# A change to a kernel

A Trainium2 kernel in Tile for eight cores. Each change is traced through the code before it is run; then its result is given, and at the end why.

## The inputs

From the reference program:

~~~python
D_MODEL = 1024
BATCH = 1
SEQ = 1024
DEPTH = 2
N_MIXERS = 2
N_GLA = (DEPTH + 1) // 2
N_DIFF = DEPTH // 2
GLA_HEADS = 4
GLA_DK = D_MODEL // 2
GLA_DV = D_MODEL
GLA_HK = GLA_DK // GLA_HEADS
GLA_HV = GLA_DV // GLA_HEADS
GLA_GATE_RANK = 16
GLA_TAU = 16.0
GLA_CHUNK = 64
DIFF_HEADS = 8
DIFF_HEAD_DIM = D_MODEL // (2 * DIFF_HEADS)
Q_BLOCK = 128
D_FF = -(-8 * D_MODEL // (3 * 256)) * 256
NORM_EPS = 1e-6
SUBLN_EPS = 1e-5
kernel_name = "hybrid_gla_diffattn_swiglu"
_drawn_inputs = setup_float32
def setup_float32(seed: int = 0) -> dict:
    key = jax.random.key(0)
    ks = jax.random.split(key, 20)
    D = D_MODEL
    def w(k, shape, fan_in):
        return jax.random.normal(k, shape, jnp.float32) * fan_in ** -0.5
    def gain(k, shape):
        return 1.0 + 0.02 * jax.random.normal(k, shape, jnp.float32)
    gla_in_w = 2 * GLA_DK + 2 * GLA_DV
    return {
        "x": jax.random.normal(ks[0], (BATCH, SEQ, D), jnp.float32),
        "gla_w_in": w(ks[1], (N_GLA, D, gla_in_w), D),
        "gla_w_gate_a": w(ks[2], (N_GLA, D, GLA_GATE_RANK), D),
        "gla_w_gate_b": w(ks[3], (N_GLA, GLA_GATE_RANK, GLA_DK), GLA_GATE_RANK),
        "gla_b_gate": 0.1 * jax.random.normal(ks[4], (N_GLA, GLA_DK), jnp.float32),
        "gla_norm": gain(ks[5], (N_GLA, GLA_HV)),
        "gla_w_out": w(ks[6], (N_GLA, GLA_DV, D), GLA_DV),
        "diff_w_in": w(ks[7], (N_DIFF, D, 3 * D), D),
        "diff_lam_q1": 0.1 * jax.random.normal(ks[8], (N_DIFF, DIFF_HEAD_DIM), jnp.float32),
        "diff_lam_k1": 0.1 * jax.random.normal(ks[9], (N_DIFF, DIFF_HEAD_DIM), jnp.float32),
        "diff_lam_q2": 0.1 * jax.random.normal(ks[10], (N_DIFF, DIFF_HEAD_DIM), jnp.float32),
        "diff_lam_k2": 0.1 * jax.random.normal(ks[11], (N_DIFF, DIFF_HEAD_DIM), jnp.float32),
        "diff_norm": gain(ks[12], (N_DIFF, 2 * DIFF_HEAD_DIM)),
        "diff_w_out": w(ks[13], (N_DIFF, D, D), D),
        "norm_mixer": gain(ks[14], (DEPTH, D)),
        "norm_ffn": gain(ks[15], (DEPTH, D)),
        "ffn_w_in": w(ks[16], (DEPTH, D, 2 * D_FF), D),
        "ffn_w_out": w(ks[17], (DEPTH, D_FF, D), D_FF),
        "norm_final": gain(ks[18], (D,)),
    }
def setup_float32(seed=0):
    import zlib
    import numpy as np
    out = dict(_drawn_inputs(seed))
    spreads = {}
    factors = {'gla_norm': 3.797,
     'diff_lam_k1': 8.0,
     'diff_lam_q2': 8.0,
     'diff_norm': 6.419,
     'norm_ffn': 2.761,
     'norm_final': 2.902}
    for name, (base, spread) in spreads.items():
        noise = np.random.default_rng([zlib.crc32(name.encode()), seed]).standard_normal(out[name].shape)
        drawn = base * np.exp(spread * noise) if base else spread * noise
        out[name] = __import__('jax').numpy.asarray(drawn.astype(out[name].dtype))
    for name, factor in factors.items():
        out[name] = (out[name] * factor).astype(out[name].dtype)
    return out
def setup_inputs():
    return {k: jnp.asarray(v).astype(jnp.bfloat16) for k, v in setup_float32(0).items()}
~~~

## The kernel

This version passes the check below. Parts that the changes do not touch are left out, as marked.

~~~python
import math
import ml_dtypes
import numpy as np
from concourse import bass, mybir
from concourse.libnrt import ArmIdentity
from concourse.masks import make_identity
from concourse.replica_groups import get_dma_mask_from_physical
BF = mybir.dt.bfloat16
F32 = mybir.dt.float32
ACT = mybir.ActivationFunctionType
ALU = mybir.AluOpType
AX = mybir.AxisListType
GROUPS = [list(range(8))]
LAMBDA_INIT = 0.8 - 0.6 * math.exp(-0.3)
F0 = 256
F1 = 96
def input_shard_spec():
    return {"x": (None, "core_a", None)}
def kernel(tc, ins, outs):
    nc = tc.nc
    out = outs[0]
    pid = nc.sync.partition_id()
    from contextlib import ExitStack
    with ExitStack() as ctx:
# ... lines 25 to 33 left out
        def psum_layout(**bufs):
            pstack.close()
            for nme, n in bufs.items():
                mm[nme] = pstack.enter_context(tc.psum_pool(name=f"ps_{nme}", bufs=n, reuse_waits="tile"))
        def bank(dt=F32, shape=None):
            return mm["bank"].tile(shape or [128, 512], dt, name="bank", tag="bank")
        psum_layout(bank=7)
        wsrc = cpool.tile([128, 512], BF, name="wsrc")
        nc.vector.memset(wsrc[:], 0.5)
        def warm(n):
            ps = bank()
            for i in range(n):
                nc.tensor.matmul(ps[:], lhsT=wsrc[:, 0:128], rhs=wsrc[:], start=(i == 0), stop=(i == n - 1))
# ... lines 47 to 57 left out
        cstb = cpool.tile([128, 512], BF, name="cstb")
        xh = wpool.tile([128, 4, 1024], BF, name="xh")
        xd = ins["x"][0].rearrange("(t p) c -> p t c", p=128)
        xraw = cpool.tile([128, 1024], BF, name="xraw")
        cols = [slice(256 * p, 256 * p + 256) for p in range(4)]
        nc.scalar.dma_start(out=xh[:, :, cols[0]], in_=xd[:, :, cols[0]])
        nc.sync.dma_start(out=xraw[:], in_=ins["x"][0][bass.ds((pid % 4) * 128, 128), :])
        vrow = cpool.tile([16, 128], BF, name="vrow")
        nc.scalar.dma_start(out=vrow[:], in_=ins["norm_mixer"].rearrange("a (k p) -> (a k) p", p=128))
        cst = cpool.tile([128, 128], F32, name="cst")
        ident_f = cst[:, 0:128]
        eyeb = cpool.tile([128, 128], BF, name="eyeb")
# ... lines 70 to 74 left out
        def sync_load(out, in_, gate=None):
            ld = nc.sync.dma_start(out=out, in_=in_)
            if gate is not None:
                tc.add_manual_dep(
                    ld.ins,
                    gate.ins.name,
                    mybir.DependencyInfo(mybir.DependencyClass.Sync, mybir.DependencyReason.DATA),
                    reason="weights queue behind the exchange",
                )
            return ld
        nc.scalar.dma_start(out=xh[:, :, cols[1]], in_=xd[:, :, cols[1]])
        for p in range(2, 4):
            nc.sync.dma_start(out=xh[:, :, cols[p]], in_=xd[:, :, cols[p]])
        NM = 16
        NV = 20
        vrow2 = cpool.tile([NV, 128], BF, name="vrow2")
        half = pid // 4
        head = pid % 4
        gw = ins["gla_w_in"][0].rearrange("(k p) c -> p k c", p=128)
        wga = wpool.tile([128, 8, 16], BF, name="wga")
        nc.scalar.dma_start(out=wga[:], in_=ins["gla_w_gate_a"][0].rearrange("(k p) c -> p k c", p=128))
        wk = wpool.tile([128, 8, 128], BF, name="wk")
        nc.sync.dma_start(out=wk[:], in_=gw[:, :, bass.ds(head * 128 + 512, 128)])
        flag = cpool.tile([128, 2], F32, name="flag")
        nc.sync.dma_start(out=flag[:], in_=flag_d[bass.ds(pid, 1)].rearrange("o p f -> (o p) f"))
        nc.sync.dma_start(out=vrow2[19:20, :], in_=ins["gla_b_gate"][:, bass.ds(head * 128, 128)])
        wb = wpool.tile([16, 128], BF, name="wb")
        nc.sync.dma_start(out=wb[:], in_=ins["gla_w_gate_b"][0][:, bass.ds(head * 128, 128)])
        nc.sync.dma_start(out=vrow2[0:16, :], in_=ins["norm_ffn"].rearrange("a (k p) -> (a k) p", p=128))
        nc.sync.dma_start(out=vrow2[16:17, :], in_=ins["diff_norm"][:, :])
        nc.sync.dma_start(out=vrow2[17:19, :], in_=ins["gla_norm"].rearrange("a (k p) -> (a k) p", p=128))
        wq = wpool.tile([128, 8, 128], BF, name="wq")
        wv = wpool.tile([128, 8, 256], BF, name="wv")
        wr = wpool.tile([128, 8, 256], BF, name="wr")
        wo_gla = wpool.tile([128, 8, 1024], BF, name="wo_gla", tag="womix")
        dw = ins["diff_w_in"][0].rearrange("(k p) c -> p k c", p=128)
        wdq = wpool.tile([128, 8, 128], BF, name="wdq")
        wdk = wpool.tile([128, 8, 128], BF, name="wdk")
        wdv = wpool.tile([128, 8, 128], BF, name="wdv")
        lam_in = cpool.tile([128, 4, 64], BF, name="lam_in")
        gfin = cpool.tile([128, 1024], BF, name="gfin")
        def load_ffn_in(layer, gate):
            w = ins["ffn_w_in"][layer].rearrange("(k p) c -> p k c", p=128)
            w0 = wpool.tile([128, 8, 2, F0], BF, name=f"fin0_{layer}", tag="fin0")
            w1 = wpool.tile([128, 8, 2, F1], BF, name=f"fin1_{layer}", tag="fin1")
            for u in range(2):
                sync_load(w0[:, :, u, :], w[:, :, bass.ds(pid * 352 + u * 2816, F0)], gate)
            for u in range(2):
                sync_load(w1[:, :, u, :], w[:, :, bass.ds(pid * 352 + u * 2816 + F0, F1)], gate)
            return w0, w1
        def load_ffn_out(layer, t, parts, gate):
            w = ins["ffn_w_out"][layer]
            for r in parts:
                if r < 8:
                    sync_load(
                        t[:, 2 * r : 2 * r + 2, :],
                        w[r * 352 : r * 352 + F0, :].rearrange("(t p) c -> p t c", p=128),
                        gate,
                    )
                    continue
                k = r - 8
                p = 0
                while p < 128:
                    flat = k * 128 + p
                    rr, c = divmod(flat, F1)
                    n = min(F1 - c, 128 - p)
                    row = rr * 352 + F0 + c
                    sync_load(t[p : p + n, 16 + k, :], w[row : row + n, :], gate)
                    p += n
        ones_f = cpool.tile([128, 128], F32, name="ones_f")
        nc.vector.memset(ones_f[:], 1.0)
        mhalf = cpool.tile([128, 8], F32, name="mhalf")
        nc.vector.memset(mhalf[:], -0.5)
        vcol = cpool.tile([128, NM + NV], F32, name="vcol")
        vps = bank(BF, shape=[128, NM])
        dnorm = cpool.tile([128, 1], F32, name="dnorm")
        nbg = cpool.tile([128, 1], F32, name="nbg")
        def more_vectors():
            vps = ptp.tile([128, NV], BF, name="vps2", tag="tp")
            nc.tensor.transpose(vps[:], vrow2[:], ident[0:NV, 0:NV])
            return vps
        def spread_vectors(vps):
            nc.vector.tensor_copy(vcol[:, NM : NM + NV], vps[:])
            nc.vector.tensor_scalar(nbg[:], vcol[:, 35:36], -1.0, None, ALU.mult)
            nc.vector.tensor_scalar(dnorm[:], vcol[:, 32:33], 1.0 - LAMBDA_INIT, None, ALU.mult)
        def rsqrt(out_ap, in_ap, n, eps):
            nc.gpsimd.tensor_scalar(out_ap, in_ap, 1.0 / n, eps, ALU.mult, ALU.add)
            nc.gpsimd.tensor_tensor(out_ap, out_ap, mhalf[:, 0 : out_ap.shape[-1]], ALU.pow)
        class Gather:
            pass
        phys = {a.logical: a.pa for a in (ArmIdentity(k, n=128) for k in range(128))}
        class Peers:
            def __init__(self, arm):
                self.arm = arm
                self.rank = arm.logical % 8
                self.base = arm.logical - self.rank
            def engines(self, src, dst):
                return get_dma_mask_from_physical(phys[self.base + src].phys, phys[self.base + dst].phys)
            def send(self, cc, out_ap, in_ap, sem, dst, local=None):
                cc.remote_dma(
                    out_ap,
                    in_ap,
                    remote_sem=sem,
                    local_sem=local,
                    pid=phys[self.base + dst].pnc,
                    routing_id=self.arm.pa.rid,
                    dma_engine_mask=self.engines(self.rank, dst),
                )
            def inc(self, srcs):
                return sum(self.engines(r, self.rank).bit_count() for r in srcs)
            def sent(self, dsts):
                return sum(self.engines(self.rank, r).bit_count() for r in dsts)
            def group(self):
                g = self.rank - self.rank % 4
                return range(g, g + 4)
        def each_core():
            for arm in tc.SwitchCoreId(engines=[mybir.EngineType.Pool], n=128):
                yield Peers(arm)
        def norm_gather(idx, pieces, produce, finish, gcol, with_rows, mid=None, early=None):
# ... lines 194 to 197 left out
            ss = apool.tile([128, np_], F32, name=f"ss{idx}", tag="ss")
            junk = apool.tile([128, 512], BF, name=f"sqj{idx}", tag="sqj")
            xt = apool.tile([128, 8 * 8 * 128], BF, name=f"xt{idx}", tag="xt")
# ... lines 201 to 205 left out
            pay = apool.tile([128, npay], F32, name=f"pay{idx}", tag="pay")
            pall = apool.tile([128, 8, npay], F32, name=f"pall{idx}", tag="pall")
# ... lines 208 to 213 left out
            ) as cc:
                produce(0, 0)
                produce(0, 1)
                for h, (k0, n) in enumerate(zip(starts, pieces)):
# ... lines 218 to 224 left out
                    tp = ptp.tile([128, n, 128], BF, name=f"tp{idx}_{h}", tag="tp")
# ... lines 226 to 230 left out
                    mine = apool.tile([128, n, 128], BF, name=f"mine{idx}_{h}", tag=f"mine{h}")
# ... lines 232 to 246 left out
                g.piece_trigger = cc.last_trigger
                if mid is not None:
                    mid(g)
                tot = apool.tile([128, 1], F32, name=f"tot{idx}", tag="tot")
# ... lines 251 to 253 left out
                if with_rows:
                    diag = apool.tile([128, 128], F32, name=f"diag{idx}", tag="diag")
                    nc.vector.tensor_scalar(diag[:], ident_f, rcol, None, ALU.mult)
                    rp = ptp.tile([128, 128], F32, name=f"rp{idx}", tag="tp")
                    nc.tensor.matmul(rp[:], lhsT=ones_f[:], rhs=diag[:], start=True, stop=True)
# ... lines 259 to 262 left out
                cc.wait_inc(cc.sems[np_], inc, acquire=[pall[:]])
            g.trigger = cc.last_trigger
            g.pall = pall
            g.own = rcol
            g.rcol = lambda t: pall[:, t, npay - 1 : npay]
            g.rows = lambda a, b: pall[:, a:b, 0:128]
            return g
        gstack = ExitStack()
        gpool = gstack.enter_context(tc.sbuf_pool(name="gla", bufs=1))
        rmask = gpool.tile([128, 4, 128], BF, name="rmask")
        Ko = gpool.tile([128, 4, 128], BF, name="Ko")
        A = gpool.tile([128, 4, 128], BF, name="A")
        nc.gpsimd.memset(rmask[:], 1.0)
        nc.gpsimd.memset(rmask[:, :, 0:1], 0.0)
        nc.gpsimd.memset(Ko[:, :, 64:128], 0.0)
        nc.gpsimd.memset(A[:, :, 0:64], 0.0)
        spj = gpool.tile([128, 1], F32, name="spj")
        nc.scalar.activation(spj[:], mhalf[:, 0:1], ACT.Square)
        xT = gpool.tile([128, 8, 4, 128], BF, name="xT")
        tok = lambda k, t: xT[:, k, t, :]
        mov = lambda k: xT[:, k]
        pay0 = gpool.tile([128, 1], F32, name="pay0")
        pall0 = gpool.tile([128, 8, 1], F32, name="pall0")
        tot0 = gpool.tile([128, 1], F32, name="tot0")
        sq0 = gpool.tile([128, 1024], BF, name="sq0")
        with tc.collective(replica_groups=GROUPS, shared_outs=[pall0[:]], sems=1) as cc:
            nc.scalar.activation(sq0[:], xraw[:], ACT.Square, accum_out=tot0[:])
            nc.scalar.activation(spj[:], mhalf[:, 0:1], ACT.Softplus)
            nc.gpsimd.tensor_scalar(pay0[:], tot0[:], 1.0 / 1024, 1e-6, ALU.mult, ALU.add)
            paid = nc.gpsimd.tensor_tensor(pay0[:], pay0[:], mhalf[:, 0:1], ALU.pow)
            inc = cc.remote_dma_broadcast_einops(
                pall0[:], pay0[:], remote_sem=cc.sems[0], repeat="R p f -> S p R f"
            )
            cc.wait_inc(cc.sems[0], inc, acquire=[pall0[:]])
            begun = cc.last_trigger
        for p in range(4):
            tp = bank(BF, shape=[128, 2, 4, 128])
            for kk in range(2):
                k = 2 * p + kk
                for t in range(4):
                    nc.tensor.transpose(tp[:, kk, t, :], xh[:, t, k * 128 : k * 128 + 128], ident)
            if p == 0:
                nc.tensor.transpose(vps[:], vrow[:], ident[0:NM, 0:NM])
                nc.vector.tensor_copy(vcol[:, 0:NM], vps[:])
            for kk in range(2):
                k = 2 * p + kk
                if p > 1 and kk == 1:
                    nc.scalar.activation(xT[:, k], tp[:, kk], ACT.Copy, scale=vcol[:, k : k + 1])
                else:
                    nc.vector.tensor_scalar(xT[:, k], tp[:, kk], vcol[:, k : k + 1], None, ALU.mult)
            if p < 3:
                warm(1)
        sync_load(wv[:], gw[:, :, bass.ds(head * 256 + 1024, 256)], paid)
        sync_load(wq[:], gw[:, :, bass.ds(head * 128, 128)], begun)
        sync_load(wr[:], gw[:, :, bass.ds(head * 256 + 2048, 256)], begun)
        sync_load(cstb[:, 128:512], cstb_d[:, 128:512], begun)
        sync_load(cst[:], cst_d[:, :], begun)
        for j in range(2):
            sync_load(
                wo_gla[:, 4 * j : 4 * j + 4, :],
                ins["gla_w_out"][0][j * 512 : j * 512 + 512, :].rearrange("(k p) c -> p k c", p=128),
                begun,
            )
        fout = wpool.tile([128, 22, 1024], BF, name="fout_0", tag="fout")
        def fview(t):
            return t[:].rearrange("p c l -> p (c l)")
        S16 = 1.0 / 16.0
        BIG = 1e36
        Sin = gpool.tile([128, 256], BF, name="Sin")
        scc = ctx.enter_context(ExitStack())
        oTm = apool.tile([128, 4, 256], BF, name="oTm", tag="oT")
        ssr = apool.tile([128, 4], F32, name="ssr")
        cc = scc.enter_context(tc.collective(replica_groups=GROUPS, shared_outs=[Sin[:], oTm[:], ssr[:]], sems=4))
        zp = bank(shape=[128, 4, 16])
        kp = bank(shape=[128, 4, 128])
        def project(ps, w, ks_):
            for k in ks_:
                nc.tensor.matmul(ps[:], lhsT=w[:, k, :], rhs=mov(k), start=(k == 0), stop=(k == 7))
        vv = more_vectors()
        for k in range(8):
            for t in range(4):
                nc.tensor.matmul(
                    zp[:, t, :], lhsT=tok(k, t), rhs=wga[:, k, :], start=(k == 0 and t == 0), stop=(k == 7 and t == 3)
                )
        project(kp, wk, range(4))
        rl = gpool.tile([128, 4, 1], F32, name="rl")
        rhi = gpool.tile([128, 4, 1], F32, name="rhi")
        nc.vector.tensor_scalar(rhi[:], pall0[:, 4:8], flag[:, 0:1], None, ALU.mult)
        nc.vector.scalar_tensor_tensor(rl[:], pall0[:, 0:4], flag[:, 1:2], rhi[:], ALU.mult, ALU.add)
        zb = gpool.tile([128, 4, 16], BF, name="zb")
        nc.vector.tensor_tensor(zb[:], zp[:], rl[:].broadcast_to([128, 4, 16]), ALU.mult)
        spread_vectors(vv)
        r2 = gpool.tile([128, 4], F32, name="r2")
        nc.gpsimd.tensor_tensor(r2[:], rl[:, :, 0], rl[:, :, 0], ALU.mult)
        epsr = apool.tile([128, 1], F32, name="epsr")
        nc.gpsimd.tensor_tensor(epsr[:], pay0[:], pay0[:], ALU.mult)
        zps = ptp.tile([16, 4, 128], BF, name="zps", tag="tp")
        for t in range(4):
            nc.tensor.transpose(zps[:, t, :], zb[:, t, :], ident)
        zT = gpool.tile([16, 4, 128], BF, name="zT")
        nc.vector.tensor_copy(zT[:], zps[:])
        vz = gpool.tile([128, 4, 256], BF, name="vz")
        vps = [bank(shape=[128, 2, 256]) for _ in range(2)]
        def value(t, ks_=range(8)):
            for k in ks_:
                nc.tensor.matmul(vps[t // 2][:, t % 2, :], lhsT=tok(k, t), rhs=wv[:, k, :], start=(k == 0), stop=(k == 7))
        up = bank()
        nc.tensor.matmul(up[:], lhsT=wb[:], rhs=fview(zT), start=True, stop=True)
        project(kp, wk, range(4, 8))
        value(0)
        value(1)
        value(2)
        value(3)
        u = gpool.tile([128, 4, 128], F32, name="u")
        nc.scalar.activation(fview(u), up[:], ACT.Softplus, scale=-1.0, bias=nbg[:])
        nc.scalar.activation(spj[:], mhalf[:, 0:1], ACT.Exp)
        C = gpool.tile([128, 4, 128], F32, name="C")
        C4 = C[:].rearrange("p c (b l) -> p c b l", b=2)
        Do = gpool.tile([128, 4, 64], F32, name="Do")
        D = gpool.tile([128, 4, 2, 64], F32, name="D")
        bC = gpool.tile([128, 4, 1], F32, name="bC")
        for h in range(2):
            cs = slice(2 * h, 2 * h + 2)
            flat = slice(256 * h, 256 * h + 256)
            nc.vector.tensor_tensor_scan(fview(C)[:, flat], fview(rmask)[:, flat], fview(u)[:, flat], 0.0, ALU.mult, ALU.add)
            nc.vector.tensor_scalar(bC[:, cs], C[:, cs, 127:128], -S16, None, ALU.mult)
        nc.gpsimd.tensor_tensor(D[:], C4, C4[:, :, :, 31:32].broadcast_to([128, 4, 2, 64]), ALU.subtract)
        nc.gpsimd.tensor_tensor(Do[:], C4[:, :, 0, :], C4[:, :, 1, 31:32].broadcast_to([128, 4, 64]), ALU.subtract)
        bf = lambda nme, shape: gpool.tile(shape, BF, name=nme)
        Eq, Ed, Ekd, Ek = (bf(n, [128, 4, 128]) for n in ("Eq", "Ed", "Ekd", "Ek"))
        Qe, Qp, Qd, Kd, Ke, KeT = (bf(n, [128, 4, 128]) for n in ("Qe", "Qp", "Qd", "Kd", "Ke", "KeT"))
        Eo = bf("Eo", [128, 4, 64])
        dec = gpool.tile([128, 4, 1], F32, name="dec")
        Dh = D[:].rearrange("p c b l -> p (c b l)")
        P = gpool.tile([128, 4], F32, name="P")
        for t in range(2):
            nc.vector.tensor_scalar(vz[:, t, :], vps[0][:, t, :], r2[:, t : t + 1], None, ALU.mult)
        for c in range(4):
            nc.scalar.activation(Ek[:, c, :], C[:, c, :], ACT.Exp, scale=S16, bias=bC[:, c, :])
        for h in range(2):
            cs = slice(2 * h, 2 * h + 2)
            nc.vector.tensor_tensor(Ke[:, cs], Ek[:, cs], kp[:, cs], ALU.mult)
        nc.scalar.activation(dec[:], bC[:], ACT.Exp)
        nc.scalar.activation(fview(Ekd), Dh, ACT.Exp, scale=S16)
        for t in range(2, 4):
            nc.scalar.activation(vz[:, t, :], vps[1][:, t - 2, :], ACT.Copy, scale=r2[:, t : t + 1])
        ktp = ptp.tile([128, 4, 128], BF, name="ktp", tag="tp")
        for c in range(4):
            nc.tensor.transpose(ktp[:, c, :], Ke[:, c, :], ident)
        nc.vector.tensor_copy(KeT[:], ktp[:])
        nc.vector.scalar_tensor_tensor(Kd[:], Ekd[:], BIG, kp[:], ALU.min, ALU.mult)
        qp = bank(shape=[128, 4, 128])
        project(qp, wq, range(2))
        nc.gpsimd.tensor_copy(P[:, 0:1], flag[:, 0:1])
        for c in range(1, 4):
            nc.gpsimd.tensor_tensor(P[:, c : c + 1], P[:, c - 1 : c], dec[:, c - 1, :], ALU.mult)
        S = gpool.tile([128, 2, 256], F32, name="S")
        Sb = bf("Sb", [128, 3, 256])
        Sout = bf("Sout", [128, 256])
        kv = [bank(shape=[128, 2, 256]) for _ in range(2)]
        for c in range(4):
            nc.tensor.matmul(kv[c // 2][:, c % 2, :], lhsT=KeT[:, c, :], rhs=vz[:, c, :], start=True, stop=True)
        nc.scalar.activation(S[:, 0, :], kv[0][:, 0, :], ACT.Copy)
        nc.vector.scalar_tensor_tensor(S[:, 0, :], S[:, 0, :], dec[:, 1, :], kv[0][:, 1, :], ALU.mult, ALU.add)
        nc.vector.scalar_tensor_tensor(S[:, 1, :], S[:, 0, :], dec[:, 2, :], kv[1][:, 0, :], ALU.mult, ALU.add)
        gone = nc.vector.scalar_tensor_tensor(Sout[:], S[:, 1, :], dec[:, 3, :], kv[1][:, 1, :], ALU.mult, ALU.add)
        for peer in each_core():
            peer.send(cc, Sin[:], Sout[:], cc.sems[0], peer.rank ^ 4)
            cc.wait_inc(cc.sems[0], peer.inc([peer.rank ^ 4]), acquire=[Sin[:]])
        fin = load_ffn_in(0, gone)
        project(qp, wq, range(2, 8))
        nc.scalar.activation(Eo[:], Do[:], ACT.Exp, scale=S16)
        nc.scalar.activation(fview(Ed), Dh, ACT.Exp, scale=-S16)
        nc.scalar.activation(Eq[:], C[:], ACT.Exp, scale=-S16)
        nc.vector.tensor_tensor(Ko[:, :, 0:64], Eo[:], kp[:, :, 0:64], ALU.mult)
        nc.vector.scalar_tensor_tensor(Qd[:], Ed[:], BIG, qp[:], ALU.min, ALU.mult)
        nc.vector.tensor_tensor(Qe[:], Eq[:], qp[:], ALU.mult)
        nc.scalar.activation(spj[:], mhalf[:, 0:1], ACT.Silu)
        nc.scalar.activation(Sb[:, 0, :], kv[0][:, 0, :], ACT.Copy)
        for c in range(2):
            nc.scalar.activation(Sb[:, c + 1, :], S[:, c, :], ACT.Copy)
        sr = bf("sr", [128, 4, 256])
        rps = {}
        def gate(c):
            rps[c] = rps[0] if c == 1 else bank(shape=[128, 2, 256])
            for k in range(8):
                nc.tensor.matmul(rps[c][:, c % 2, :], lhsT=tok(k, c), rhs=wr[:, k, :], start=(k == 0), stop=(k == 7))
        def gate_out(c):
            nc.scalar.activation(sr[:, c, :], rps[c][:, c % 2, :], ACT.Silu, scale=rl[:, c, :])
        gate(0)
        pd = bank(shape=[128, 4, 128])
        for c in range(4):
# ... lines 455 to 467 left out
        for c in range(4):
            nc.scalar.activation(Qp[:, c, :], Qe[:, c, :], ACT.Copy, scale=P[:, c : c + 1])
        nc.vector.reciprocal(epsr[:], epsr[:])
        nc.vector.tensor_scalar(epsr[:], epsr[:], 128e-6, None, ALU.mult)
        gate(1)
        gate_out(0)
        gate_out(1)
        po = [bank(shape=[128, 2, 256]) for _ in range(2)]
        for c in range(4):
            ps = po[c // 2][:, c % 2, :]
            nc.tensor.matmul(ps, lhsT=A[:, c, :], rhs=vz[:, c, :], start=(c % 2 == 0), stop=False)
            if c:
                nc.tensor.matmul(ps, lhsT=Qe[:, c, :], rhs=Sb[:, c - 1, :], start=False, stop=False)
        og = bf("og", [128, 4, 256])
        sq = bf("sq", [128, 256])
        ssg = gpool.tile([128, 4], F32, name="ssg")
        for c in range(4):
            nc.tensor.matmul(
                po[c // 2][:, c % 2, :], lhsT=Qp[:, c, :], rhs=Sin[:], start=False, stop=(c % 2 == 1)
            )
        gate(2)
        gate(3)
        for c in range(4):
            nc.scalar.activation(sq[:], po[c // 2][:, c % 2, :], ACT.Square, accum_out=ssg[:, c : c + 1])
        nc.vector.tensor_tensor(og[:, 0:2, :], po[0][:], sr[:, 0:2, :], ALU.mult)
        for c in range(2, 4):
            gate_out(c)
            oged = nc.vector.tensor_tensor(og[:, c, :], po[1][:, c - 2, :], sr[:, c, :], ALU.mult)
        warm(11)
        for peer in each_core():
# ... lines 498 to 502 left out
            inc = peer.inc(peer.group())
            cc.wait_inc(cc.sems[2], inc, acquire=[ssr[:]])
            cc.wait_inc(cc.sems[1], inc, acquire=[oTm[:]])
            cc.wait_inc(cc.sems[3], 2 * peer.sent(peer.group()), acquire_for_writing=[og[:], ssg[:]])
        scc.close()
        gstack.close()
        load_ffn_out(0, fout, range(3), oged)
        rh = apool.tile([128, 4], F32, name="rh")
        nc.gpsimd.tensor_scalar(rh[:], ssr[:], 1.0 / 256, epsr[:], ALU.mult, ALU.add)
        for h in range(2):
            sl = slice(2 * h, 2 * h + 2)
            nc.gpsimd.tensor_tensor(rh[:, sl], rh[:, sl], mhalf[:, 0:2], ALU.pow)
        dgs = []
        for h in range(2):
            dg = apool.tile([128, 2, 128], BF, name=f"dg{h}", tag="dg", bufs=2)
            nc.vector.tensor_scalar(dg[:, 0, :], ident, rh[:, 2 * h : 2 * h + 1], None, ALU.mult)
            nc.scalar.activation(dg[:, 1, :], ident, ACT.Copy, scale=rh[:, 2 * h + 1 : 2 * h + 2])
            dgs.append(dg)
        oT = []
        for h in range(2):
# ... lines 523 to 528 left out
            oT.append([apool.tile([128, 2, 128], BF, name=f"oTg{h}{j}") for j in range(2)])
            nc.vector.tensor_scalar(oT[h][0][:], ps[:, 0], vcol[:, 33:34], None, ALU.mult)
            nc.scalar.activation(oT[h][1][:], ps[:, 1], ACT.Copy, scale=vcol[:, 34:35])
        x = cpool.tile([128, 1024], F32, name="xres")
        xb = apool.tile([128, 1024], BF, name="xb")
        class Out:
            def __init__(self, prev, pieces):
                self.prev = prev
                self.pieces = pieces
                ends = [128 * sum(pieces[: i + 1]) for i in range(len(pieces))]
                self.sl = [slice(e - 128 * n, e) for e, n in zip(ends, pieces)]
                self.acc = {}
            def bank(self, p):
                if p not in self.acc:
                    self.acc[p] = bank(shape=[128, 128 * self.pieces[p]])
                return self.acc[p]
            def finish(self, p, want_b=True):
                sl = self.sl[p]
                def after():
                    nc.vector.tensor_tensor(x[:, sl], self.acc[p][:], self.prev[:, sl], ALU.add)
                if want_b:
                    nc.vector.tensor_tensor(xb[:, sl], self.acc[p][:], self.prev[:, sl], ALU.add)
                return xb[:, sl], after
        class GlaOut(Out):
            def produce(self, p, part):
                for r in range(4 * part, 4 * part + 4):
                    nc.tensor.matmul(
                        self.bank(p)[:],
                        lhsT=oT[r // 4][r % 2][:, r // 2 % 2, :],
                        rhs=wo_gla[:, r, self.sl[p]],
                        start=(r == 0),
                        stop=(r == 7),
                    )
        class FfnStart:
            def __init__(self, w0):
                self.w0 = w0
            def __call__(self, g):
                self.pss = {t: bank(shape=[128, 2, F0]) for t in range(5)}
                for t in range(5):
                    for k in g.ks[0]:
                        nc.tensor.matmul(
                            self.pss[t][:], lhsT=g.tok(k, t), rhs=self.w0[:, k], start=(k == 0), stop=(k == 7)
                        )
        def ffn(layer, hg, fin, begun, fout, extra, pieces, loads):
            w0, w1 = fin
            hid = [
                apool.tile([128, 8, F0], BF, name=f"hid0_{layer}", tag="hid0"),
                apool.tile([128, 8, F1], BF, name=f"hid1_{layer}", tag="hid1"),
            ]
            rec = [
                apool.tile([128, 8, F0], BF, name=f"rec0_{layer}", tag="rec0"),
                apool.tile([128, 8, F1], BF, name=f"rec1_{layer}", tag="rec1"),
# ... lines 581 to 583 left out
            def turn(gi):
# ... lines 585 to 587 left out
                dst = apool.tile([128, n, 128], BF, name=f"hT{layer}_{gi}", tag=f"hT{gi}")
# ... lines 589 to 597 left out
            for g, (w, F) in enumerate(((w0, F0), (w1, F1))):
                for ts in (range(5), range(5, 8)):
# ... lines 600 to 609 left out
                    for t in ts:
                        sg = apool.tile([128, F], BF, name=f"sg{layer}_{g}_{t}", tag=f"sg{g}", bufs=3)
# ... lines 612 to 615 left out
                    if g == 0 and ts[0] == 0:
                        extra()
                    if g == 1 and ts[0] == 0:
                        turn(0)
                        turn(1)
# ... lines 621 to 626 left out
            class FfnOut(Out):
                def mms(self, p, ts):
                    for t in ts:
                        nc.tensor.matmul(
                            self.bank(p)[:],
                            lhsT=hT[t],
                            rhs=fout[:, t, self.sl[p]],
                            start=(t == 0),
                            stop=(t == 21),
                        )
                def produce(self, p, part):
                    if p == 0 and part == 0:
                        self.mms(0, range(16))
                        self.mms(1, range(16))
                        turn(2)
                        turn(3)
                    lo = 16 if p < 2 else 0
                    if p > 0:
                        self.mms(p, range(lo, lo + 4) if part == 0 else range(lo + 4, 22))
                    elif part == 0:
                        self.mms(p, range(lo, 22))
            return FfnOut(x, pieces)
        go = GlaOut(xraw, [1, 2, 2, 3])
        begun = FfnStart(fin[0])
        h1 = norm_gather(1, go.pieces, go.produce, go.finish, 16, False, early=begun)
        dstack = ExitStack()
        dpool = dstack.enter_context(tc.sbuf_pool(name="diff", bufs=1, reuse_waits="tile"))
        qa = [dpool.tile([128, 1024], BF, name=f"qa{a}") for a in range(2)]
        ka = [dpool.tile([128, 1024], BF, name=f"ka{a}") for a in range(2)]
        MROW = (64, 0)
        vx = dpool.tile([128, 8, 129], BF, name="vx")
        mxp = [dpool.tile([128, 8, 128], BF, name=f"mxp{a}") for a in range(2)]
        def clear():
            for a in range(2):
                lo = slice(64, 128) if a == 0 else slice(0, 64)
                nc.gpsimd.memset(qa[a][lo, :], 0.0)
                nc.gpsimd.memset(ka[a][lo, :], 0.0)
                nc.gpsimd.memset(ka[a][MROW[a] : MROW[a] + 1, :], -1.0)
                nc.gpsimd.memset(mxp[a][:], 0.0)
            nc.gpsimd.memset(vx[:, :, 128:129], 1.0)
        load_ffn_out(0, fout, range(3, 8), h1.trigger)
        def diff_loads(g, trigger):
            if g == 0:
                load_ffn_out(0, fout, range(8, 14), trigger)
                return
            sync_load(wdk[:], dw[:, :, bass.ds(pid * 128 + 1024, 128)], trigger)
            sync_load(wdq[:], dw[:, :, bass.ds(pid * 128, 128)], trigger)
            sync_load(wdv[:], dw[:, :, bass.ds(pid * 128 + 2048, 128)], trigger)
            for i, nme in enumerate(["diff_lam_q1", "diff_lam_k1", "diff_lam_q2", "diff_lam_k2"]):
                sync_load(lam_in[:, i, :], ins[nme][:, :].broadcast_to([128, 64]), trigger)
        ff = ffn(0, h1, fin, begun, fout, clear, [2, 2, 2, 2], diff_loads)
        tok4 = lambda ap: ap.rearrange("p (c l) -> p c l", l=128)
        kb = [bank() for _ in range(2)]
        qb = [bank() for _ in range(2)]
        def qk_part(h, piece):
            for w, bs, hh in ((wdk, kb, 0), (wdq, qb, 0), (wdk, kb, 1), (wdq, qb, 1)):
                for k in h.ks[piece]:
                    nc.tensor.matmul(bs[hh][:], lhsT=w[:, k, :], rhs=h.mov(k, hh), start=(k == 0), stop=(k == 7))
        def attn_mid(h):
            for piece in range(2):
                qk_part(h, piece)
        h2 = norm_gather(2, ff.pieces, ff.produce, ff.finish, 8, True, attn_mid)
        qk_part(h2, 2)
        qk_part(h2, 3)
        wo_diff = wpool.tile([128, 8, 1024], BF, name="wo_diff", tag="womix")
        for j in range(2):
            sync_load(
                wo_diff[:, 4 * j : 4 * j + 4, :],
                ins["diff_w_out"][0][j * 512 : j * 512 + 512, :].rearrange("(k p) c -> p k c", p=128),
                h2.trigger,
            )
        fin = load_ffn_in(1, h2.trigger)
        fout = wpool.tile([128, 22, 1024], BF, name="fout_1", tag="fout")
        load_ffn_out(1, fout, range(14), h2.trigger)
        sync_load(gfin[:], ins["norm_final"].rearrange("(o d) -> o d", o=1).broadcast_to([128, 1024]), h2.trigger)
        lprod = cpool.tile([128, 2, 64], F32, name="lprod")
        nc.vector.tensor_tensor(lprod[:], lam_in[:, 0::2, :], lam_in[:, 1::2, :], ALU.mult)
        lsum = cpool.tile([128, 2], F32, name="lsum")
        nc.vector.reduce_sum(lsum[:], lprod[:], axis=AX.X)
        lexp = cpool.tile([128, 2], F32, name="lexp")
        nc.scalar.activation(lexp[:], lsum[:], ACT.Exp)
        neglam = cpool.tile([128, 1], F32, name="neglam")
# ... lines 709 to 711 left out
        def evac(hh):
            for dst, bs in ((ka, kb), (qa, qb)):
                for a in range(2):
                    pr = slice(64 * a, 64 * a + 64)
                    nc.vector.tensor_tensor(
                        tok4(dst[a][pr, hh * 512 : hh * 512 + 512]),
                        tok4(bs[hh][pr, :]),
                        h2.pall[pr, 4 * hh : 4 * hh + 4, 0:128],
                        ALU.mult,
                    )
        def best(i, a):
            ps = mm["wide"].tile([128, 8, 128], F32, name="wide", tag="wide")
# ... lines 724 to 736 left out
        def rows(i):
            ps = ptp.tile([128, 2, 128], F32, name="mrow", tag="tp")
            for a in range(2):
                nc.tensor.matmul(ps[:, a, :], lhsT=mxp[a][:, i, :], rhs=ident, start=True, stop=True)
            for a in range(2):
                mr = MROW[a]
                nc.scalar.activation(qa[a][mr : mr + 1, i * 128 : i * 128 + 128], ps[mr : mr + 1, a, :], ACT.Copy)
        PT = [dpool.tile([128, 36 * 128], BF, name=f"PT{a}") for a in range(2)]
        offs = [i * (i + 1) // 2 * 128 for i in range(8)]
# ... lines 746 to 763 left out
        od = dpool.tile([128, 8, 128], F32, name="od")
        ORDER = [1, 3, 5, 7, 6, 4, 2, 0]
        GRP = ((0, 4), (4, 6), (6, 8))
        ssd = [dpool.tile([128, b - a], F32, name=f"ssd{a}") for a, b in GRP]
        rsd = dpool.tile([128, 8, 2], F32, name="rsd")
        odT = dpool.tile([128, 8, 128], BF, name="odT")
        pos = {}
        def ssq(n):
            g = 0 if n < 4 else n // 2 - 1
            return ssd[g][:, n - GRP[g][0] : n - GRP[g][0] + 1]
        def values(n):
# ... lines 775 to 782 left out
            if n < 5:
                pos[n] = dpool.tile([128, 2, 129], F32, name=f"pos{n}", tag="pos", bufs=3)
# ... lines 785 to 787 left out
        def recip(n):
            nc.vector.reciprocal(rsd[:, n, :], pos[n][:, :, 128])
        def weigh(n):
            o1 = dpool.tile([128, 128], F32, name=f"o1_{n}", tag="o1", bufs=3)
            eng = nc.gpsimd if n < 5 else nc.vector
            eng.tensor_scalar(o1[:], pos[n][:, 1, 0:128], rsd[:, n, 1:2], neglam[:], ALU.mult, ALU.mult)
            return o1
        def combine(n, o1):
            nc.vector.scalar_tensor_tensor(
                od[:, n, :], pos[n][:, 0, 0:128], rsd[:, n, 0:1], o1[:], ALU.mult, ALU.add
            )
        def square(n):
            sqd = dpool.tile([128, 128], F32, name=f"sqd{n}", tag="sqd", bufs=2)
            nc.vector.scalar_tensor_tensor(
                sqd[:], od[:, n, :], 1.0, od[:, n, :], ALU.mult, ALU.mult, accum_out=ssq(n)
            )
        def subroot(g):
            rsqrt(ssd[g][:], ssd[g][:], 128, 1e-5)
        def subnorm(g):
            lo, hi = GRP[g]
            idx = sorted(range(lo, hi), key=lambda n: ORDER[n])
            otp = ptp.tile([128, 4, 128], BF, name="otp", tag="tp")
            for m, n in enumerate(idx):
                ob = dpool.tile([128, 128], BF, name=f"ob{n}", tag="ob", bufs=3)
# ... lines 812 to 818 left out
        def project_v(c0):
            ps = bank(shape=[128, 4, 128])
            for j in range(4):
                for k in range(8):
                    nc.tensor.matmul(
                        ps[:, j, :], lhsT=h2.tok(k, c0 + j), rhs=wdv[:, k, :], start=(k == 0), stop=(k == 7)
                    )
            for j in range(4):
                nc.scalar.activation(vx[:, c0 + j, 0:128], ps[:, j, :], ACT.Copy, scale=h2.rcol(c0 + j))
# ... lines 828 to 879 left out
        oT2 = apool.tile([128, 8, 128], BF, name="oT2", tag="oT")
# ... lines 881 to 887 left out
            def produce(self, p, part):
                for r in range(4 * part, 4 * part + 4):
                    nc.tensor.matmul(
                        self.bank(p)[:],
                        lhsT=oT2[:, r, :],
                        rhs=wo_diff[:, r, self.sl[p]],
                        start=(r == 0),
                        stop=(r == 7),
                    )
        do = DiffOut(x, [1, 2, 2, 3])
        begun = FfnStart(fin[0])
        h3 = norm_gather(3, do.pieces, do.produce, do.finish, 24, False, early=begun)
        ff = ffn(1, h3, fin, begun, fout, lambda: None, [2, 2, 3, 1], lambda g, trigger: None)
        fss = apool.tile([128, 4], F32, name="fss")
        fj = apool.tile([128, 512], BF, name="fj", tag="sqj")
        ypool = ctx.enter_context(tc.sbuf_pool(name="y", bufs=1, reuse_waits="tile"))
        xg = ypool.tile([128, 1024], F32, name="xg")
        y = [ypool.tile([128, 256], BF, name=f"y{h}") for h in range(4)]
        yall = [ypool.tile([128, 8, 256], BF, name=f"yall{h}") for h in range(4)]
        with tc.collective(replica_groups=GROUPS, shared_outs=[t[:] for t in yall], sems=4) as cc:
# ... lines 908 to 916 left out
            ftot = apool.tile([128, 1], F32, name="ftot")
# ... lines 918 to 935 left out
~~~

## The check

Each version is built for the chip and then run in the instruction-level simulator with its race detector on. The run must end, and the outputs must be finite and agree with the reference within bounds. A version can fail by a data race, a semaphore race, a deadlock, NaN or inf, wrong values, a read of memory that it has not written, or a refusal by the build. The simulator fills memory that was never written with NaN and refuses most reads of bytes that still belong to an earlier tile. Tile gives a tile its slot at its first write; tiles of one tag take their slots in the order in which the code first writes them, while other ready work may be reordered; a deadlock over slots is found when the kernel is built.

## Change 1, to the kernel above

~~~diff
--- before.py
+++ after.py
@@ -92,9 +92,9 @@
         head = pid % 4
         gw = ins["gla_w_in"][0].rearrange("(k p) c -> p k c", p=128)
         wga = wpool.tile([128, 8, 16], BF, name="wga")
-        nc.scalar.dma_start(out=wga[:], in_=ins["gla_w_gate_a"][0].rearrange("(k p) c -> p k c", p=128))
+        nc.sync.dma_start(out=wga[:], in_=ins["gla_w_gate_a"][0].rearrange("(k p) c -> p k c", p=128))
         wk = wpool.tile([128, 8, 128], BF, name="wk")
-        nc.sync.dma_start(out=wk[:], in_=gw[:, :, bass.ds(head * 128 + 512, 128)])
+        nc.sync.dma_start(out=wk[:, 0:4], in_=gw[:, 0:4, bass.ds(head * 128 + 512, 128)])
         flag = cpool.tile([128, 2], F32, name="flag")
         nc.sync.dma_start(out=flag[:], in_=flag_d[bass.ds(pid, 1)].rearrange("o p f -> (o p) f"))
         nc.sync.dma_start(out=vrow2[19:20, :], in_=ins["gla_b_gate"][:, bass.ds(head * 128, 128)])
@@ -119,9 +119,10 @@
             w1 = wpool.tile([128, 8, 2, F1], BF, name=f"fin1_{layer}", tag="fin1")
             for u in range(2):
                 sync_load(w0[:, :, u, :], w[:, :, bass.ds(pid * 352 + u * 2816, F0)], gate)
-            for u in range(2):
-                sync_load(w1[:, :, u, :], w[:, :, bass.ds(pid * 352 + u * 2816 + F0, F1)], gate)
-            return w0, w1
+            def rest(gate):
+                for u in range(2):
+                    sync_load(w1[:, :, u, :], w[:, :, bass.ds(pid * 352 + u * 2816 + F0, F1)], gate)
+            return (w0, w1), rest
         def load_ffn_out(layer, t, parts, gate):
             w = ins["ffn_w_out"][layer]
             for r in parts:
@@ -286,10 +287,9 @@
         tot0 = gpool.tile([128, 1], F32, name="tot0")
         sq0 = gpool.tile([128, 1024], BF, name="sq0")
         with tc.collective(replica_groups=GROUPS, shared_outs=[pall0[:]], sems=1) as cc:
-            nc.scalar.activation(sq0[:], xraw[:], ACT.Square, accum_out=tot0[:])
-            nc.scalar.activation(spj[:], mhalf[:, 0:1], ACT.Softplus)
+            squared = nc.scalar.activation(sq0[:], xraw[:], ACT.Square, accum_out=tot0[:])
             nc.gpsimd.tensor_scalar(pay0[:], tot0[:], 1.0 / 1024, 1e-6, ALU.mult, ALU.add)
-            paid = nc.gpsimd.tensor_tensor(pay0[:], pay0[:], mhalf[:, 0:1], ALU.pow)
+            nc.gpsimd.tensor_tensor(pay0[:], pay0[:], mhalf[:, 0:1], ALU.pow)
             inc = cc.remote_dma_broadcast_einops(
                 pall0[:], pay0[:], remote_sem=cc.sems[0], repeat="R p f -> S p R f"
             )
@@ -306,23 +306,27 @@
                 nc.vector.tensor_copy(vcol[:, 0:NM], vps[:])
             for kk in range(2):
                 k = 2 * p + kk
-                if p > 1 and kk == 1:
+                if p > 0 and kk == 1:
                     nc.scalar.activation(xT[:, k], tp[:, kk], ACT.Copy, scale=vcol[:, k : k + 1])
                 else:
                     nc.vector.tensor_scalar(xT[:, k], tp[:, kk], vcol[:, k : k + 1], None, ALU.mult)
             if p < 3:
                 warm(1)
-        sync_load(wv[:], gw[:, :, bass.ds(head * 256 + 1024, 256)], paid)
+        nc.scalar.activation(spj[:], mhalf[:, 0:1], ACT.Softplus)
+        sync_load(wk[:, 4:8], gw[:, 4:8, bass.ds(head * 128 + 512, 128)], squared)
+        sync_load(wv[:], gw[:, :, bass.ds(head * 256 + 1024, 256)], squared)
         sync_load(wq[:], gw[:, :, bass.ds(head * 128, 128)], begun)
         sync_load(wr[:], gw[:, :, bass.ds(head * 256 + 2048, 256)], begun)
         sync_load(cstb[:, 128:512], cstb_d[:, 128:512], begun)
         sync_load(cst[:], cst_d[:, :], begun)
-        for j in range(2):
-            sync_load(
-                wo_gla[:, 4 * j : 4 * j + 4, :],
-                ins["gla_w_out"][0][j * 512 : j * 512 + 512, :].rearrange("(k p) c -> p k c", p=128),
-                begun,
-            )
+        def load_wo(parts, gate):
+            for j in parts:
+                sync_load(
+                    wo_gla[:, 2 * j : 2 * j + 2, :],
+                    ins["gla_w_out"][0][j * 256 : j * 256 + 256, :].rearrange("(k p) c -> p k c", p=128),
+                    gate,
+                )
+        load_wo(range(3), begun)
         fout = wpool.tile([128, 22, 1024], BF, name="fout_0", tag="fout")
         def fview(t):
             return t[:].rearrange("p c l -> p (c l)")
@@ -338,20 +342,18 @@
         def project(ps, w, ks_):
             for k in ks_:
                 nc.tensor.matmul(ps[:], lhsT=w[:, k, :], rhs=mov(k), start=(k == 0), stop=(k == 7))
-        vv = more_vectors()
         for k in range(8):
             for t in range(4):
                 nc.tensor.matmul(
                     zp[:, t, :], lhsT=tok(k, t), rhs=wga[:, k, :], start=(k == 0 and t == 0), stop=(k == 7 and t == 3)
                 )
-        project(kp, wk, range(4))
+        project(kp, wk, range(2))
         rl = gpool.tile([128, 4, 1], F32, name="rl")
         rhi = gpool.tile([128, 4, 1], F32, name="rhi")
         nc.vector.tensor_scalar(rhi[:], pall0[:, 4:8], flag[:, 0:1], None, ALU.mult)
         nc.vector.scalar_tensor_tensor(rl[:], pall0[:, 0:4], flag[:, 1:2], rhi[:], ALU.mult, ALU.add)
         zb = gpool.tile([128, 4, 16], BF, name="zb")
         nc.vector.tensor_tensor(zb[:], zp[:], rl[:].broadcast_to([128, 4, 16]), ALU.mult)
-        spread_vectors(vv)
         r2 = gpool.tile([128, 4], F32, name="r2")
         nc.gpsimd.tensor_tensor(r2[:], rl[:, :, 0], rl[:, :, 0], ALU.mult)
         epsr = apool.tile([128, 1], F32, name="epsr")
@@ -361,6 +363,8 @@
             nc.tensor.transpose(zps[:, t, :], zb[:, t, :], ident)
         zT = gpool.tile([16, 4, 128], BF, name="zT")
         nc.vector.tensor_copy(zT[:], zps[:])
+        project(kp, wk, range(2, 4))
+        spread_vectors(more_vectors())
         vz = gpool.tile([128, 4, 256], BF, name="vz")
         vps = [bank(shape=[128, 2, 256]) for _ in range(2)]
         def value(t, ks_=range(8)):
@@ -372,7 +376,6 @@
         value(0)
         value(1)
         value(2)
-        value(3)
         u = gpool.tile([128, 4, 128], F32, name="u")
         nc.scalar.activation(fview(u), up[:], ACT.Softplus, scale=-1.0, bias=nbg[:])
         nc.scalar.activation(spj[:], mhalf[:, 0:1], ACT.Exp)
@@ -395,13 +398,13 @@
         dec = gpool.tile([128, 4, 1], F32, name="dec")
         Dh = D[:].rearrange("p c b l -> p (c b l)")
         P = gpool.tile([128, 4], F32, name="P")
-        for t in range(2):
-            nc.vector.tensor_scalar(vz[:, t, :], vps[0][:, t, :], r2[:, t : t + 1], None, ALU.mult)
         for c in range(4):
             nc.scalar.activation(Ek[:, c, :], C[:, c, :], ACT.Exp, scale=S16, bias=bC[:, c, :])
         for h in range(2):
             cs = slice(2 * h, 2 * h + 2)
             nc.vector.tensor_tensor(Ke[:, cs], Ek[:, cs], kp[:, cs], ALU.mult)
+        for t in range(2):
+            nc.vector.tensor_scalar(vz[:, t, :], vps[0][:, t, :], r2[:, t : t + 1], None, ALU.mult)
         nc.scalar.activation(dec[:], bC[:], ACT.Exp)
         nc.scalar.activation(fview(Ekd), Dh, ACT.Exp, scale=S16)
         for t in range(2, 4):
@@ -409,6 +412,7 @@
         ktp = ptp.tile([128, 4, 128], BF, name="ktp", tag="tp")
         for c in range(4):
             nc.tensor.transpose(ktp[:, c, :], Ke[:, c, :], ident)
+        value(3)
         nc.vector.tensor_copy(KeT[:], ktp[:])
         nc.vector.scalar_tensor_tensor(Kd[:], Ekd[:], BIG, kp[:], ALU.min, ALU.mult)
         qp = bank(shape=[128, 4, 128])
@@ -429,7 +433,8 @@
         for peer in each_core():
             peer.send(cc, Sin[:], Sout[:], cc.sems[0], peer.rank ^ 4)
             cc.wait_inc(cc.sems[0], peer.inc([peer.rank ^ 4]), acquire=[Sin[:]])
-        fin = load_ffn_in(0, gone)
+        load_wo(range(3, 4), gone)
+        fin, rest = load_ffn_in(0, gone)
         project(qp, wq, range(2, 8))
         nc.scalar.activation(Eo[:], Do[:], ACT.Exp, scale=S16)
         nc.scalar.activation(fview(Ed), Dh, ACT.Exp, scale=-S16)
@@ -506,7 +511,8 @@
             cc.wait_inc(cc.sems[3], 2 * peer.sent(peer.group()), acquire_for_writing=[og[:], ssg[:]])
         scc.close()
         gstack.close()
-        load_ffn_out(0, fout, range(3), oged)
+        rest(oged)
+        load_ffn_out(0, fout, range(2), oged)
         rh = apool.tile([128, 4], F32, name="rh")
         nc.gpsimd.tensor_scalar(rh[:], ssr[:], 1.0 / 256, epsr[:], ALU.mult, ALU.add)
         for h in range(2):
@@ -664,7 +670,7 @@
                 nc.gpsimd.memset(ka[a][MROW[a] : MROW[a] + 1, :], -1.0)
                 nc.gpsimd.memset(mxp[a][:], 0.0)
             nc.gpsimd.memset(vx[:, :, 128:129], 1.0)
-        load_ffn_out(0, fout, range(3, 8), h1.trigger)
+        load_ffn_out(0, fout, range(2, 8), h1.trigger)
         def diff_loads(g, trigger):
             if g == 0:
                 load_ffn_out(0, fout, range(8, 14), trigger)
@@ -695,7 +701,8 @@
                 ins["diff_w_out"][0][j * 512 : j * 512 + 512, :].rearrange("(k p) c -> p k c", p=128),
                 h2.trigger,
             )
-        fin = load_ffn_in(1, h2.trigger)
+        fin, rest = load_ffn_in(1, h2.trigger)
+        rest(h2.trigger)
         fout = wpool.tile([128, 22, 1024], BF, name="fout_1", tag="fout")
         load_ffn_out(1, fout, range(14), h2.trigger)
         sync_load(gfin[:], ins["norm_final"].rearrange("(o d) -> o d", o=1).broadcast_to([128, 1024]), h2.trigger)
~~~

### Trace

1. The hunks in order.
- `wga` load moves from `nc.scalar` to `nc.sync`. The first `wk` load shrinks to `wk[:, 0:4]`.
- `load_ffn_in` loads only `w0`. The `w1` loads go into a closure `rest(gate)`, and the return value becomes `(w0, w1), rest`.
- The sum-of-squares activation is named `squared`, the name `paid` goes, and the Softplus on `spj` leaves the collective block.
- The odd `kk` evacuation goes to ACT from p = 1 instead of p = 2. Softplus follows the loop. New `wk[:, 4:8]` load; both it and `wv` are gated by `squared`. `wo_gla` is loaded by `load_wo` in quarters, three of them under `begun`.
- `more_vectors()` and `spread_vectors` move after the `zT` copy (tag "tp"). `project(kp, wk, range(4))` splits into `range(2)` and `range(2, 4)`.
- `value(3)` leaves the group after `value(2)`.
- The `vz` loop for t = 0, 1 moves after the `Ke` products.
- `value(3)` reappears after the `ktp` transposes.
- `load_wo(range(3, 4), gone)`, the unpacking of `fin, rest`, `rest(oged)`, and `fout` parts split at 2 instead of 3.
- Layer 1 unpacks `fin, rest` and calls `rest(h2.trigger)`.

2. `wga` and `wk`. `wga` is read by the `zp` matmuls, well after its load on either queue; Tile derives the wait from the tile's access history. Are all eight k slices of `wk` written before they are read? `wk[:, 0:4]` comes from the first load and `wk[:, 4:8]` from the new load with columns `gw[:, 4:8, ...]`. The reads are `project(kp, wk, range(2))`, `range(2, 4)` and `range(4, 8)`, all traced after both loads. Each k from 0 to 7 occurs once, with start at 0 and stop at 7, in the single tile `kp`. Shapes are 128 x 4 x 128 on both sides. Nothing is missing there.

3. The gate `squared`. Could the sync queue block on itself? `squared` reads `xraw`, whose load is issued on sync much earlier than the gated loads, and it needs nothing that a later sync load brings. The removed name `paid` had one printed use, the `wv` gate, which is replaced. No cycle follows.

4. `xT` evacuation. With p = 1, kk = 1, slice k = 3 is written by ACT with `scale=vcol[:, 3:4]`. `vcol[:, 0:NM]` is written in trip p = 0, before it. ACT may read PSUM, and `xT` is SBUF. The two engines touch the same PSUM tile `tp`; Tile serialises a same-bank pair of engines within a tensor, so there is no collision. Trips p = 2 and 3 already took this form.

5. `load_wo`. For j = 0, 1, 2 the destination slices are 0:2, 2:4, 4:6 and the source rows 0:256, 256:512, 512:768. For j = 3, slice 6:8 takes rows 768:1024. Each rearranges to 128 x 2 x 1024. All eight slices are written before `GlaOut.produce` reads `wo_gla[:, r, ...]`, because j = 3 is traced right after the state exchange.

6. The moved vectors. Does anything read `nbg` or `vcol[:, 16:36]` before `spread_vectors`? The first printed reader is `bias=nbg[:]` in the Softplus of `up`, which comes after the new call. On tag "tp" the order of first writes becomes `zps`, `vps2`, `ktp`. `zps` is read by the `zT` copy before `vps2` is written, and `vps2` is read by `spread_vectors` before `ktp`. Even a single slot can go round without a cycle.

7. `value`. The helper writes `vps[t // 2][:, t % 2, :]`, so t = 0 and 1 fill bank tile `vps[0]` and t = 2 and 3 fill `vps[1]`, halves 0 and 1. Before the change all four were traced before any `vz`. After it, three are: `value(0)`, `value(1)`, `value(2)`. At this point `vps[1][:, 1, :]` has no writer.

8. Who reads that half, and when? The reader is
`for t in range(2, 4): nc.scalar.activation(vz[:, t, :], vps[1][:, t - 2, :], ACT.Copy, scale=r2[:, t : t + 1])`.
The diff leaves it in place: one hunk ends with the `for t in range(2, 4):` line and the next begins at `ktp = ptp.tile(...)`, with one unchanged line between, the activation itself. The order of code after the change is therefore the activations for t = 2 and t = 3, then `ktp` and its four transposes, then `value(3)`.
Trip t = 2 reads `vps[1][:, 0, :]`, written by `value(2)`. Trip t = 3 reads `vps[1][:, 1, :]`, 256 fp32 columns that only `value(3)` writes, and `value(3)` is later in the trace.

9. Could scheduling still put `value(3)` first? Tile takes dependencies from program order of accesses. A read followed by a write of the same bytes is a write-after-read edge, so `value(3)` is held until the t = 3 activation has finished. The reverse order cannot arise.
Could the bytes have been written under this tile in some other way? `value(2)` has its output in `[:, 0, :]` only: its first matmul with start clears written bits over the bank, and the Trainium skill's PSUM page says that this clears bits, not data. It leaves the other half's data alone.

10. What do the bytes hold? Pool "bank" has 7 slots. First writes before `vps[1]` include four `tp` tiles, the old `vps`, three `warm` tiles, `zp`, `kp`, `up` and `vps[0]`, that is 12. So slots have been reused, and the second half of `vps[1]` holds an earlier tile's bytes, or fill if none reached them. Either is a read the simulator refuses. The stale data would go to `vz[:, 3, :]`, then to `kv[1][:, 1, :]`, `Sout` and the peer.

11. Remaining places. `vz` for t = 0, 1 now after `Ke`: it reads `vps[0]`, complete, and is used by `kv` later. `rest(oged)` writes `w1`; the body of `ffn` that reads it is partly left out, but it is traced after. `fout` parts are 0, 1, then 2 to 7, then 8 to 13: all 14. Layer 1 calls `rest` at once. `FfnStart(fin[0])` still receives `w0`, as `fin` is the pair.

12. Weighing. Steps 2 to 6 and 11 show no fault. Steps 7 to 10 show a read traced before its only writer, certain on every schedule. The expected failure is a read of PSUM bytes not written by this tile, at the t = 3 activation of `vz`, ahead of any NaN or wrong value in an output.

Verdict before the run: it reads memory that it has not written, or goes out of bounds (chance of passing: 3 in 100).

### Result

The version read memory that it had not written, or went out of bounds.

~~~text
concourse.bass_interp.WorkerFailure: Worker process crashed during simulation: 1 (exit code 1), 2 (exit code 1), 3 (exit code 1), 4 (exit code 1), 5 (exit code 1), 6 (exit code 1), 7 (exit code 1), 8 (exit code 1)
Worker 1 raised RuntimeError: Attempt to read data for psum tensor bank_325 (id: 15) accessed memory that's potentially conflicting with
- bank_234 (line 39, id: 8)
(The other workers' errors are in this exception's `raised`, and on stderr.)
~~~

## Trying a fix

Steps 7 to 10 found it: bank_325 is likely `vps[1]`, whose half 1 the t = 3 copy reads before `value(3)`, while bank_234 (id 8) still owns bytes there. The copies must follow `value(3)`; moving them keeps the transposes ahead of those matmuls, as the change intended.

~~~diff
--- before.py
+++ after.py
@@ -408,10 +408,10 @@
         nc.scalar.activation(dec[:], bC[:], ACT.Exp)
         nc.scalar.activation(fview(Ekd), Dh, ACT.Exp, scale=S16)
-        for t in range(2, 4):
-            nc.scalar.activation(vz[:, t, :], vps[1][:, t - 2, :], ACT.Copy, scale=r2[:, t : t + 1])
         ktp = ptp.tile([128, 4, 128], BF, name="ktp", tag="tp")
         for c in range(4):
             nc.tensor.transpose(ktp[:, c, :], Ke[:, c, :], ident)
         value(3)
+        for t in range(2, 4):
+            nc.scalar.activation(vz[:, t, :], vps[1][:, t - 2, :], ACT.Copy, scale=r2[:, t : t + 1])
         nc.vector.tensor_copy(KeT[:], ktp[:])
         nc.vector.scalar_tensor_tensor(Kd[:], Ekd[:], BIG, kp[:], ALU.min, ALU.mult)
~~~

Both halves of `vps[1]` now have their writer before either copy, and the `kv` matmuls still come after all of `vz`. The order of first writes on tags "bank" and "tp" stays as it was, and `value(3)` needs nothing from the copies, so no slot cycle arises. What remains is a fault that the first one hid, such as in the split weight loads or the regrouped gates, whose readers are partly left out. Chance of passing: 90 in 100.

The patched version passed the check.

The pass confirms that the two copies behind `value(3)` cure the fault and that no second fault shows; the patched version was not run on a chip. `value(3)` keeps its new place. The t = 2 copy reads only half 0, so it did not have to move: by the code, moving the t = 3 copy alone would also do. The weight-load hunks passed only together with the rest.

## Why change 1 failed

The rule is the check's: most reads of bytes that still belong to an earlier tile are refused, this copy's among them, even when the tile that is read already has its slot. Before the change, `value(3)` stood ahead of the unchanged copies and protected them. A chip would be harmed (not run): the Trainium skill's PSUM page says that bytes a start matmul does not write keep old, readable data, so `vz[:, 3, :]` and `Sout` would be wrong.

The trace in hindsight. The forecast was right. Steps 8 and 9 decided it, and they hold. Recounted: 12 printed "bank" tiles before `vps[1]` against 7 slots, and 14 `fout` parts. Step 10 left open whether the bytes were refused as an earlier tile's or were NaN fill; the message settles the former. Step 11 partly rested on the left-out body of `ffn`, which the failing run does not reach, but the patched version keeps those hunks and passed.

To carry over. When a change moves one call of a helper that fills part of a tile, find every unchanged reader of that part, including lines between hunks, and check that the call still precedes it; Tile keeps the written order of a read and a later write.
